# A change to a kernel

A Trainium2 kernel in raw Bass. Each change is traced through the code before it is run; then its result is given, and at the end why.

## The inputs

From the reference program:

~~~python
D_MODEL = 1024
BATCH = 1
SEQ = 512
DEPTH = 1
N_META = 16
BLOCK_Q = 128
RMS_EPS = 1e-6
FOX_HEADS = 8
FOX_HEAD_DIM = 64
FOX_WIDTH = FOX_HEADS * FOX_HEAD_DIM
FORGET_BIAS_INIT = 3.0
MLA_HEADS = 8
MLA_Q_RANK = 384
MLA_KV_RANK = 256
MLA_NOPE_DIM = 64
MLA_ROPE_DIM = 32
MLA_QK_DIM = MLA_NOPE_DIM + MLA_ROPE_DIM
MLA_V_DIM = 64
MLA_WIDTH = MLA_HEADS * MLA_V_DIM
ROPE_THETA = 10000.0
MIX_WIDTH = FOX_WIDTH + MLA_WIDTH
IN_SPLITS = [FOX_WIDTH, FOX_WIDTH, FOX_WIDTH, FOX_HEADS, MLA_Q_RANK, MLA_KV_RANK, MLA_ROPE_DIM]
IN_OFFSETS = [sum(IN_SPLITS[:i + 1]) for i in range(len(IN_SPLITS) - 1)]
IN_COLS = sum(IN_SPLITS)
N_GROUPS = 4
EXPERTS_PER_GROUP = 8
N_EXPERTS = N_GROUPS * EXPERTS_PER_GROUP
TOP_K = 2
D_EXPERT = 256
kernel_name = "hymba_fox_mla_hier_moe"
_drawn_inputs = setup_inputs
def setup_inputs(seed: int = 0) -> dict:
    key = jax.random.key(seed)
    ks = jax.random.split(key, 24)
    f32 = jnp.float32
    def nrm(k, shape, scale):
        return jax.random.normal(k, shape, f32) * scale
    def gain(k, shape):
        return 1.0 + 0.02 * jax.random.normal(k, shape, f32)
    return {
        "x": nrm(ks[0], (BATCH, SEQ, D_MODEL), 1.0),
        "meta_tokens": nrm(ks[1], (N_META, D_MODEL), 1.0),
        "g_attn": gain(ks[2], (DEPTH, D_MODEL)),
        "w_in": nrm(ks[3], (DEPTH, D_MODEL, IN_COLS), D_MODEL ** -0.5),
        "b_f": FORGET_BIAS_INIT + 0.1 * jax.random.normal(ks[4], (DEPTH, FOX_HEADS), f32),
        "g_fox_q": gain(ks[5], (DEPTH, FOX_HEAD_DIM)),
        "g_fox_k": gain(ks[6], (DEPTH, FOX_HEAD_DIM)),
        "g_q_lat": gain(ks[7], (DEPTH, MLA_Q_RANK)),
        "w_uq": nrm(ks[8], (DEPTH, MLA_Q_RANK, MLA_HEADS * MLA_QK_DIM), MLA_Q_RANK ** -0.5),
        "g_kv_lat": gain(ks[9], (DEPTH, MLA_KV_RANK)),
        "w_ukv": nrm(ks[10], (DEPTH, MLA_KV_RANK, MLA_HEADS * (MLA_NOPE_DIM + MLA_V_DIM)), MLA_KV_RANK ** -0.5),
        "g_mla_q": gain(ks[11], (DEPTH, MLA_QK_DIM)),
        "g_mla_k": gain(ks[12], (DEPTH, MLA_QK_DIM)),
        "g_fox_out": gain(ks[13], (DEPTH, FOX_WIDTH)),
        "g_mla_out": gain(ks[14], (DEPTH, MLA_WIDTH)),
        "w_o": nrm(ks[15], (DEPTH, MIX_WIDTH, D_MODEL), MIX_WIDTH ** -0.5),
        "g_ffn": gain(ks[16], (DEPTH, D_MODEL)),
        "w_group": nrm(ks[17], (DEPTH, D_MODEL, N_GROUPS), D_MODEL ** -0.5),
        "b_group": nrm(ks[18], (DEPTH, N_GROUPS), 0.01),
        "w_expert": nrm(ks[19], (DEPTH, D_MODEL, N_EXPERTS), D_MODEL ** -0.5),
        "b_expert": nrm(ks[20], (DEPTH, N_EXPERTS), 0.01),
        "w1": nrm(ks[21], (DEPTH, N_EXPERTS, D_MODEL, D_EXPERT), D_MODEL ** -0.5),
        "w3": nrm(ks[22], (DEPTH, N_EXPERTS, D_MODEL, D_EXPERT), D_MODEL ** -0.5),
        "w2": nrm(ks[23], (DEPTH, N_EXPERTS, D_EXPERT, D_MODEL), D_EXPERT ** -0.5),
    }
def setup_inputs(seed=0):
    import zlib
    import numpy as np
    out = dict(_drawn_inputs(seed))
    spreads = {}
    factors = {'g_fox_q': 2.904,
     'g_fox_k': 3.538,
     'g_q_lat': 3.333,
     'g_kv_lat': 2.785,
     'g_mla_q': 3.109,
     'g_mla_k': 3.626,
     'g_fox_out': 2.803,
     'g_mla_out': 3.446,
     'g_ffn': 3.317,
     'b_group': 6.445,
     'b_expert': 4.269}
    for name, (base, spread) in spreads.items():
        noise = np.random.default_rng([zlib.crc32(name.encode()), seed]).standard_normal(out[name].shape)
        drawn = base * np.exp(spread * noise) if base else spread * noise
        out[name] = __import__('jax').numpy.asarray(drawn.astype(out[name].dtype))
    for name, factor in factors.items():
        out[name] = (out[name] * factor).astype(out[name].dtype)
    return out
~~~

## The kernel

This version passes the check below. Parts that the changes do not touch are left out, as marked.

~~~python
from contextlib import ExitStack
import concourse.bass as bass
from concourse import mybir
F32 = mybir.dt.float32
F32R = mybir.dt.float32r
BF16 = mybir.dt.bfloat16
I32 = mybir.dt.int32
U32 = mybir.dt.uint32
ALU = mybir.AluOpType
ACT = mybir.ActivationFunctionType
X = mybir.AxisListType.X
P = 128
# ... lines 13 to 19 left out
NT = SEQ // P
# ... lines 21 to 23 left out
H = 8
# ... lines 25 to 74 left out
def build(nc, a, out, slots=SLOTS):
# ... lines 76 to 87 left out
    UNITS = H * NT
    MLA_TILES = list(reversed(range(NT)))
    LAST = NT - 1
    with ExitStack() as ctx:
# ... lines 92 to 102 left out
        def new(name, shape, dt=F32):
            n = 1
            for s in shape[1:]:
                n *= s
            return place(name, shape, dt, region(n * (2 if dt == BF16 else 4)))
# ... lines 108 to 140 left out
        mixn = place("mixn", [P, DK, P], F32, tail)
        mixT = place("mixT", [P, DK, P], F32, tail + 4096)
# ... lines 143 to 173 left out
        ident = new("ident", [P, P])
# ... lines 175 to 178 left out
        before = new("before", [P, P], BF16)
# ... lines 180 to 183 left out
        g_mix = new("g_mix_c", [P, DK])
# ... lines 185 to 200 left out
        rinv = [new(f"rinv{b}", [P, H]) for b in range(2)]
# ... lines 202 to 223 left out
        esels = new("esels", [P, NT, 2])
        wt = new("wt", [P, 8])
        gexp = new("gexp", [P, NG])
        coef = new("coef", [P, NT, 2])
        pos_t = new("pos_t", [P, NT, 2], I32)
        pos_y = new("pos_y", [P, NT, 2], I32)
        tok = new("tok", [P, NT], I32)
        iota_i = new("iota_i", [P, NE], I32)
        iota_f = new("iota_f", [P, NE])
        zero_i = new("zero_i", [P, P], I32)
        idx = new("idx", [slots, NE], I32)
        fb_idx = new("fb_idx", [slots, 1], I32)
# ... lines 236 to 242 stand in the diff
            return ps[:, b:b + 2, :].rearrange("p a n -> p (a n)")[:, 0:n]
        u2_rows = nc.dram_tensor("u2_rows", [SEQ, D], F32).ap()
        table = nc.dram_tensor("table", [SEQ * NE, 1], I32).ap()
        MAIN = NE * slots
        REST = SEQ - slots
        y_rows = nc.dram_tensor("y_rows", [MAIN + NE * REST, D], F32).ap()
        consts_in, masks_made, vecs_made = sem("consts_in"), sem("masks_made"), sem("vecs_made")
        ident_made, early_in, late_in = sem("ident_made"), sem("early_in"), sem("late_in")
        eps_made, dve_gf = sem("eps_made"), sem("dve_gf")
        x_in = [sem(f"x_in{t}") for t in range(NT + 1)]
        win_in = {b: sem(f"win_in_{b}") for b in BLOCK_ORDER}
# ... lines 254 to 268 left out
        pv_done, sums_inv, o_done = sem("pv_done"), sem("sums_inv"), sem("o_done")
        mix_squares, mix_inv, mix_made, mix_turned, mix_out = (sem("mix_squares"), sem("mix_inv"), sem("mix_made"),
                                                    sem("mix_turned"), sem("mix_out"))
        logits_read = sem("logits_read")
        last_mix_root, last_mix_inv = sem("last_mix_root"), sem("last_mix_inv")
        last_h_root, last_h_inv = sem("last_h_root"), sem("last_h_inv")
        wo_done, h_made, h_squares, h_inv, u2_made = (sem("wo_done"), sem("h_made"), sem("h_squares"), sem("h_inv"),
                                                    sem("u2_made"))
        u2_stored = [sem(f"u2_stored{b}") for b in range(2)]
        u2_turned, u2_out, logits_done = sem("u2_turned"), sem("u2_out"), sem("logits_done")
# ... lines 279 to 310 left out
        def unit(g):
            return (g // NT, g % NT) if g < UNITS else (g % H, MLA_TILES[(g - UNITS) // H])
        AHEAD = [3, 2]
        MISC = 3
        ACCUM = 4
        def score_bank(g):
            i = unit(g)[1]
            if g < UNITS:
                return NT if i == NT - 1 else (g // NT * (NT - 1) + i) % NT
            return (g - UNITS) % 3 * 2 if i == NT - 1 else (g - UNITS - H) % 3
        def banks_of(g):
            return {score_bank(g), score_bank(g) + (unit(g)[1] == NT - 1)}
        def bank_user_before(g):
            return max((f for f in range(g) if banks_of(f) & banks_of(g)), default=-1)
        def output_apart(g):
            return g >= UNITS and unit(g)[1] == NT - 1
        def output_place(g):
            return ps[:, 6 + g % 2, P:P + HD] if output_apart(g) else ps[:, score_bank(g), P:P + HD]
        def unit_keys(g):
            return META + P * (unit(g)[1] + 1)
        def unit_scores(g):
# ... lines 332 to 338 stand in the diff
            def step(instruction):
                count[0] += 1
                instruction.then_inc(signal, 1)
                eng.wait_ge(signal, count[0])
            return step
        def turn_freed(eng, n):
            if n < 2:
                return
            u = turns[n - 2]
            if by_act(u):
                eng.wait_ge(turn_act, sum(by_act(v) for v in turns[:n - 1]))
# ... lines 350 to 360 left out
        def _(sp):
# ... lines 362 to 369 left out
            with nc.allow_non_contiguous_dma("router weights, 36 columns"):
# ... lines 371 to 387 left out
            for p, i in enumerate(MLA_TILES):
                sp.wait_ge(u2_made, p + 1)
                if i == MLA_TILES[LAST]:
# ... lines 391 to 436 left out
        def _(pool):
            step = stepper(pool, pool_step)
            step(pool.memset(ident[:, :], 0.0))
            pool.affine_select(out=ident[:, :], in_=ident[:, :], compare_op=ALU.not_equal, fill=1.0, base=0,
                               pattern=[[-1, P]], channel_multiplier=1).then_inc(ident_made, 1)
            with nc.allow_non_contiguous_dma("small vectors"):
# ... lines 443 to 455 left out
                late_const(g_mix[:, 0:DK // 2], a["g_fox_out"][0].rearrange("(p k) -> p k", k=DK // 2))
                late_const(g_mix[:, DK // 2:], a["g_mla_out"][0].rearrange("(p k) -> p k", k=DK // 2))
# ... lines 458 to 467 left out
            step(pool.memset(tri[:, :], 1.0))
            pool.affine_select(out=tri[:, :], in_=tri[:, :], compare_op=ALU.is_ge, fill=0.0, base=0,
                               pattern=[[1, P]], channel_multiplier=-1).then_inc(masks_made, 1)
            step(pool.memset(before[:, :], 1.0))
            pool.affine_select(out=before[:, :], in_=before[:, :], compare_op=ALU.is_ge, fill=0.0, base=-1,
                               pattern=[[1, P]], channel_multiplier=-1).then_inc(masks_made, 1)
            pool.memset(ones[:, :], 1.0).then_inc(masks_made, 1)
            pool.memset(onesb[:, :], 1.0).then_inc(masks_made, 1)
            pool.iota(tok[:, :], pattern=[[P, NT]], base=0, channel_multiplier=1).then_inc(masks_made, 1)
            step(pool.iota(iota_i[:, :], pattern=[[1, NE]], base=0, channel_multiplier=0))
            pool.tensor_copy(iota_f[:, :], iota_i[:, :]).then_inc(masks_made, 1)
# ... lines 479 to 495 stand in the diff
            def h_inverse(p):
                pool.wait_ge(h_squares, p + 1)
                inverse_root(p % 2, 2, 1.0 / D).then_inc(h_inv, 1)
            def scatter(p):
                t = MLA_TILES[p]
                pool.wait_ge(pos_made, p + 1)
                for k in range(2):
                    pool.indirect_dma_start(
                        out=table, out_offset=bass.IndirectOffsetOnAxis(ap=pos_t[:, t, k:k + 1].bitcast(U32), axis=0),
                        in_=tok[:, t:t + 1], in_offset=None).then_inc(table_filled, 16)
            pool.wait_ge(table_zeroed, 16)
            mix_inverse(0)
# ... lines 508 to 516 stand in the diff
            pool.dma_start(idx[:, :], table_by_rank[0:slots, :]).then_inc(idx_in, 16)
            pool.wait_ge(idx_in, 16)
            for b in range(2):
                pool.wait_ge(u2_stored[b], 16 * NT // 2)
            for e in range(NE):
                if e >= 2:
                    pool.wait_ge(xt_done, e - 1)
                pool.indirect_dma_start(
                    out=xg[e % 2][:, :, :].rearrange("p k n -> p (k n)"), out_offset=None, in_=u2_rows,
                    in_offset=bass.IndirectOffsetOnAxis(ap=idx[:, e:e + 1].bitcast(U32), axis=0)
                ).then_inc(xg_in[e % 2], 16)
            def fetch_outputs(source):
# ... lines 529 to 566 left out
        def _(act):
# ... lines 568 to 572 left out
            def w_high(b):
# ... lines 574 to 577 left out
                for k0 in range(0, DK, DK // 2):
                    act.activation(w_hi[b][:, k0:k0 + DK // 2, :], w_in[b][:, k0:k0 + DK // 2, :], ACT.Copy
# ... lines 580 to 608 left out
            for n, u in enumerate(units):
# ... lines 610 to 619 left out
                elif b in ("k", "q"):
# ... lines 621 to 628 left out
                elif b == "ckv" or t != MT:
# ... lines 630 to 652 left out
            def mix_square(n):
                p, half = divmod(n, 2)
                act.wait_ge(o_done, UNITS + (H * (p + 1) if half else 0))
                if n >= 2:
                    act.wait_ge(mix_turned, n - 1)
                k0 = half * DK // 2
                act.activation(mixn[:, k0:k0 + DK // 2, :].rearrange("p k n -> p (k n)"),
                               o_all[:, MLA_TILES[p], half * FOX:(half + 1) * FOX], ACT.Square,
                               accum_out=ss[half][:, 0:1]).then_inc(mix_squares, 1)
            def mix_scale(n):
                p, half = divmod(n, 2)
                if p == LAST and half:
                    act.wait_ge(last_mix_inv, 1)
                else:
                    act.wait_ge(mix_inv, n + 1)
                k0 = half * DK // 2
                act.activation(mixn[:, k0:k0 + DK // 2, :],
                               o_all[:, MLA_TILES[p], half * FOX:(half + 1) * FOX]
                               .rearrange("p (n k) -> p k n", k=DK // 2),
                               ACT.Copy, scale=rinv[half][:, 0:1]).then_inc(mix_made, 1)
            def h_square(p):
                act.wait_ge(h_made, p + 1)
                if p >= 2:
                    act.wait_ge(u2_stored[p % 2], 16 * (p // 2))
                    act.wait_ge(u2_turned, 2 * (p - 1))
                act.activation(u2n[p % 2][:, :, :].rearrange("p k n -> p (k n)"), x[:, MLA_TILES[p], :],
                               ACT.Square, accum_out=ss[p % 2][:, 2:3]).then_inc(h_squares, 1)
# ... lines 680 to 685 left out
            def h_scale(p):
                if p == LAST:
                    act.wait_ge(last_h_inv, 1)
                else:
                    act.wait_ge(h_inv, p + 1)
                act.activation(u2n[p % 2][:, :, :], x[:, MLA_TILES[p], :].rearrange("p (n k) -> p k n", k=DK),
                               ACT.Copy, scale=rinv[p % 2][:, 2:3]).then_inc(u2_made, 1)
            def route_exps(p):
                act.wait_ge(gmax_made, p + 1)
                act.activation(gexp[:, :], lg[:, 0:NG], ACT.Exp, bias=wt[:, 0:1],
                               accum_out=wt[:, 1:2]).then_inc(gexp_made, 1)
                act.wait_ge(gap_made, p + 1)
                act.activation(wt[:, 4:5], wt[:, 3:4], ACT.Exp).then_inc(gap_exp, 1)
# ... lines 699 to 715 stand in the diff
                def exp(g):
                    act.wait_ge(maxed, g + 1)
                    act.activation(probs[g % PROBS][:, 0:unit_keys(g)], unit_scores(g), ACT.Exp,
                                   bias=nmax[g % PROBS][:, :], accum_out=psums[g % PROBS][:, :]).then_inc(exped, 1)
                def copy_meta(g):
                    act.wait_ge(pm_turned, g + 1)
                    act.activation(pT[g % 2][0:META, NT, :], ps[0:META, score_bank(g), 0:P], ACT.Copy
                                   ).then_inc(pm_copied, 1)
                def output(g):
                    h, i = unit(g)
                    act.wait_ge(pv_done, g + 1)
                    act.wait_ge(sums_inv, g + 1)
                    c = ph * FOX + h * HD
                    act.activation(o_all[:, i, c:c + HD], output_place(g), ACT.Copy,
                                   scale=prinv[g % 2][:, :]).then_inc(o_done, 1)
                for g in range(g0, g0 + AHEAD[ph]):
                    exp(g)
                for g in range(g0, g0 + UNITS):
# ... lines 734 to 736 left out
                    if g + AHEAD[ph] < g0 + UNITS:
# ... lines 738 to 742 left out
                output(g0 + UNITS - 1)
# ... lines 744 to 774 left out
            mix_square(2 * NT - 1)
            last_root(1, 0, 1.0 / FOX, mix_squares, 2 * NT, last_mix_root)
            mix_scale(2 * NT - 1)
            route_exps(LAST - 1)
            load_root_table()
            h_square(LAST)
            last_root(LAST % 2, 2, 1.0 / D, h_squares, NT, last_h_root)
            h_scale(LAST)
            route_exps(LAST)
# ... lines 784 to 830 left out
        def _(dve):
# ... lines 832 to 841 left out
            def w_low(b):
                for q in range(2):
                    k0 = q * DK // 2
                    dve.wait_ge(w_hi_made, 2 * split_order.index(b) + q + 1)
                    dve.tensor_tensor(w_lo[b][:, k0:k0 + DK // 2, :], w_in[b][:, k0:k0 + DK // 2, :],
                                      w_hi[b][:, k0:k0 + DK // 2, :].bitcast(F32), ALU.subtract
                                      ).then_inc(w_lo_made, 1)
            for j, t in enumerate(TOKEN_TILES):
# ... lines 850 to 852 left out
                step(dve.reciprocal(rinv[j % 2][0:r, 0:1], root[j % 2][0:r, 0:1]))
                dve.tensor_scalar(xs[j % 2][0:r, :, :], src, rinv[j % 2][0:r, 0:1], None, ALU.mult
# ... lines 855 to 858 left out
                for q in range(2):
                    k0 = q * DK // 2
                    ins = dve.tensor_tensor(
                        u_full[:, k0:k0 + DK // 2, cols(t)],
                        ps[:, 4 + 2 * (j % 2) + q, 0:DK // 2 * r].rearrange("p (k n) -> p k n", k=DK // 2),
                        g_attn[:, k0:k0 + DK // 2].unsqueeze(2).to_broadcast([P, DK // 2, r]), ALU.mult)
# ... lines 865 to 892 left out
            for n, u in enumerate(units):
# ... lines 894 to 896 left out
                if b == "ffcq":
# ... lines 898 to 900 left out
                    ins = dve.tensor_tensor(ff[0:r, t, :], bank[:, 0:H], bf_b[0:r, :], ALU.add)
                    if t == MT:
                        ins.then_inc(unit_freed, 1)
                    elif t == NT - 1:
                        ins.then_inc(ff_in, 1)
                if u in stage_no:
                    m = stage_no[u]
                    k = root_no[u]
                    if u in head_no:
                        hn = head_no[u]
                        dve.wait_ge(squares_made, hn + 1)
                        dve.tensor_reduce(ss[k % 2][0:r, :],
                                          sq[hn % 2][0:r, 0:FOX].rearrange("p (h c) -> p h c", h=H), X,
                                          ALU.add).then_inc(sums_made, 1)
                    dve.wait_ge(roots_made, k + 1)
                    w = H if u in head_no else 1
                    step(dve.reciprocal(rinv[k % 2][0:r, 0:w], root[k % 2][0:r, 0:w]))
                    if m >= 2:
                        dve.wait_ge(turned, turn_no[staged[m - 2]] + 1)
                    if u in head_no:
                        st = st_fox[m % 2]
                        dve.tensor_tensor(st[0:r, :, 0:HD], bank.rearrange("p (h c) -> p h c", h=H),
                                          rinv[k % 2][0:r, :].unsqueeze(2).to_broadcast([r, H, HD]), ALU.mult
# ... lines 924 to 928 left out
                    else:
# ... lines 930 to 932 left out
                        dve.tensor_scalar(st_lat[m % 2][0:r, 0:kk, :],
                                          bank[:, c0:c0 + w].rearrange("p (n k) -> p k n", k=kk),
                                          rinv[k % 2][0:r, 0:1], None, ALU.mult).then_inc(staged_done, 1)
# ... lines 936 to 940 left out
                                             op0=ALU.min, op1=ALU.subtract).then_inc(logf_made, 1)
                if u == ("v", NT - 1):
                    empty_turn(("cum", 0))
                if n >= 1 and units[n - 1] in stage_no and not by_act(units[n - 1]):
                    empty_turn(units[n - 1])
                if t == NT - 1 and b in ("ffcq", "v", "k"):
                    w_low(BLOCK_ORDER[BLOCK_ORDER.index(b) + 2])
            empty_turn(units[-1])
            def gained(dst, half, bank, gain, signal):
                k0 = half * DK // 2
                dve.tensor_tensor(
# ... lines 952 to 962 stand in the diff
                                  ).then_inc(h_made, 1)
            def u2_empty(p, half, bank=MISC):
                dve.wait_ge(u2_turned, 2 * p + half + 1)
                if p >= 1:
                    dve.wait_ge(logits_done, p)
                gained(u2T, half, bank, g_ffn, u2_out)
            def choose_group(p):
                dve.wait_ge(logits_done, p + 1)
                bank = router_bank(p)
                dve.tensor_tensor(lg[:, 0:NG], ps[:, bank, 0:NG], b_route[:, 0:NG], ALU.add)
                dve.tensor_tensor(lg[:, 8:8 + NE], ps[:, bank, NG:ROUTE], b_route[:, NG:], ALU.add
                                  ).then_inc(logits_read, 1)
                dve.wait_ge(logits_read, p + 1)
# ... lines 976 to 982 left out
                step(dve.tensor_reduce(within[:, :], gprod[:, :, :], X, ALU.add))
                step(dve.max(etop[:, :], within[:, :]))
                dve.tensor_tensor(wt[:, 3:4], etop[:, 1:2], etop[:, 0:1], ALU.subtract).then_inc(gap_made, 1)
            def choose_experts(p):
                i = MLA_TILES[p]
                step(dve.max_index(eidx[:, :], etop[:, :], within[:, :]))
                step(dve.tensor_copy(esel[:, :], eidx[:, 0:2]))
                dve.tensor_scalar(gf[:, 1:2], gf[:, 0:1], float(EPG), None, ALU.mult).then_inc(dve_gf, 1)
                dve.wait_ge(dve_gf, p + 1)
                step(dve.tensor_scalar(esels[:, i, :], esel[:, :], gf[:, 1:2], None, ALU.add))
                for k in range(2):
                    ins = dve.tensor_scalar(ehots[:, i, k, :], iota_f[:, :], esels[:, i, k:k + 1], None,
                                            ALU.is_equal)
                step(ins)
                dve.tensor_tensor(picks[:, i, :], ehots[:, i, 0, :], ehots[:, i, 1, :], ALU.add
                                  ).then_inc(picks_made, 1)
            def weigh(p):
                i = MLA_TILES[p]
                dve.wait_ge(gexp_made, p + 1)
                dve.wait_ge(gap_exp, p + 1)
                step(dve.tensor_scalar(wt[:, 5:6], wt[:, 4:5], 1.0, None, ALU.add))
                step(dve.tensor_tensor(wt[:, 6:7], wt[:, 5:6], wt[:, 1:2], ALU.mult))
                step(dve.reciprocal(coef[:, i, 0:1], wt[:, 6:7]))
                step(dve.tensor_tensor(coef[:, i, 1:2], coef[:, i, 0:1], wt[:, 4:5], ALU.mult))
            def positions(p):
                i = MLA_TILES[p]
                dve.wait_ge(ranked, p + 1)
                step(dve.tensor_tensor(rprod[:, :, :], ehots[:, i, :, :],
                                       ps[:, MISC, 0:NE].unsqueeze(1).to_broadcast([P, 2, NE]), ALU.mult))
                step(dve.tensor_reduce(ranks_all[:, i, :], rprod[:, :, :], X, ALU.add))
                dve.scalar_tensor_tensor(out=pos_t[:, i, :], in0=ranks_all[:, i, :], scalar=float(NE),
                                         in1=esels[:, i, :], op0=ALU.mult, op1=ALU.add)
# ... lines 1015 to 1037 stand in the diff
                    dve.wait_ge(scored, g + 1)
                    dve.tensor_reduce(nmax[g % PROBS][:, :], unit_scores(g), X, ALU.max, negate=True
                                      ).then_inc(maxed, 1)
                for g in range(g0, g0 + AHEAD[ph]):
                    row_max(g)
                for g in range(g0, g0 + UNITS):
                    chunks = unit(g)[1] + 1
                    dve.wait_ge(p_turned, g + 1)
                    dve.tensor_copy(pT[g % 2][:, 0:chunks, :].rearrange("p c n -> p (c n)"),
                                    ps[:, 6 + g % 2, 0:P * chunks]).then_inc(p_copied, 1)
                    if g >= 2:
                        dve.wait_ge(o_done, g - 1)
# ... lines 1050 to 1052 left out
                    if g + AHEAD[ph] < g0 + UNITS:
                        row_max(g + AHEAD[ph])
            attend(0)
            def rotate(dst1, dst2, a1, a2, cos, sin, tmp):
# ... lines 1057 to 1061 left out
                return dve.tensor_tensor(dst2, tmp[2], tmp[3], ALU.add)
# ... lines 1063 to 1067 left out
            for n, (kind, t) in enumerate(up_units):
# ... lines 1069 to 1072 left out
                if kind == "kv":
                    step(dve.tensor_reduce(ss[n % 2][0:r, :],
                                           sq[n % 2][0:r, 0:H * NOPE].rearrange("p (h c) -> p h c", h=H), X, ALU.add))
                    dve.tensor_scalar(ss[n % 2][0:r, :], ss[n % 2][0:r, :], kr_ss[0:r, t:t + 1], None, ALU.add
                                      ).then_inc(up_sums, 1)
                else:
                    dve.tensor_reduce(ss[n % 2][0:r, :], sq[n % 2][0:r, :].rearrange("p (h c) -> p h c", h=H), X,
                                      ALU.add).then_inc(up_sums, 1)
                dve.wait_ge(up_roots, n + 1)
                step(dve.reciprocal(rinv[n % 2][0:r, :], root[n % 2][0:r, :]))
                if n >= 2:
                    dve.wait_ge(up_turned, n - 1)
                if kind == "kv":
                    kv = pair(b0, KVUP)[0:r, :].rearrange("p (h c) -> p h c", h=H)
                    dve.tensor_tensor(st[0:r, :, NOPE:], krr[0:r, t, :].unsqueeze(1).to_broadcast([r, H, ROPE]),
                                      rinv[n % 2][0:r, :].unsqueeze(2).to_broadcast([r, H, ROPE]), ALU.mult)
                    dve.tensor_tensor(st[0:r, :, 0:NOPE], kv[:, :, 0:NOPE],
                                      rinv[n % 2][0:r, :].unsqueeze(2).to_broadcast([r, H, NOPE]), ALU.mult
                                      ).then_inc(up_staged, 1)
                else:
                    hh = H // 2
                    step(dve.tensor_tensor(
                        st[:, :, :].rearrange("p (j h) c -> p j h c", j=2),
                        ps[:, b0:b0 + 2, 0:QUP // 2].rearrange("p j (h c) -> p j h c", h=hh),
                        rinv[n % 2][:, :].rearrange("p (j h) -> p j h", j=2).unsqueeze(3)
                        .to_broadcast([P, 2, hh, MQK]), ALU.mult))
                    step(dve.tensor_tensor(rope_g[:, :, :], st[:, :, NOPE:],
                                           gr_q[:, :].unsqueeze(1).to_broadcast([P, H, ROPE]), ALU.mult))
                    rotate(st[:, :, NOPE:NOPE + HALF], st[:, :, NOPE + HALF:], rope_g[:, :, 0:HALF],
                           rope_g[:, :, HALF:], rope_cs[:, t, 0:HALF].unsqueeze(1).to_broadcast([P, H, HALF]),
                           rope_cs[:, t, HALF:].unsqueeze(1).to_broadcast([P, H, HALF]),
                           [rope_t[:, j, :, :] for j in range(4)]).then_inc(up_staged, 1)
# ... lines 1105 to 1118 stand in the diff
            choose_experts(LAST)
            positions(LAST)
            dve.wait_ge(counted, 1)
            step(dve.tensor_reduce(most[:, :], ps[:, 0, 0:NE], X, ALU.max))
            dve.tensor_scalar(over[:, :], most[:, :], float(slots), None, ALU.is_gt).then_inc(over_made, 1)
            weigh(LAST)
            def dve_turned(it, s, first):
                e = it * RING + s
                b = s % 2
                dve.wait_ge(xt_done, e + 1)
                if not first or s >= 2:
                    dve.wait_ge(h13_done, e - 1)
# ... lines 1131 to 1158 left out
            with dve.If(tripped > 0):
                dve.tensor_scalar(late[:, 0, :, :], ranks_all[:, :, :], float(slots), None, ALU.is_ge)
                step(dve.tensor_scalar(late[:, 1, :, :], esels[:, :, :], float(REST - slots), float(MAIN - slots),
                                       ALU.mult, ALU.add))
                step(dve.tensor_tensor(late[:, 0, :, :], late[:, 0, :, :], late[:, 1, :, :], ALU.mult))
                step(dve.scalar_tensor_tensor(out=late[:, 1, :, :], in0=esels[:, :, :], scalar=float(slots),
                                              in1=ranks_all[:, :, :], op0=ALU.mult, op1=ALU.add))
                dve.tensor_tensor(pos_y[:, :, :], late[:, 0, :, :], late[:, 1, :, :], ALU.add).then_inc(fb_pos, 1)
# ... lines 1167 to 1179 left out
            for t in range(NT):
                for k in range(2):
# ... lines 1182 to 1185 left out
                    ins = dve.scalar_tensor_tensor(out=x[:, t, :], in0=yg[n % 4][:, :],
                                                   scalar=coef[:, t, k:k + 1], in1=x[:, t, :], op0=ALU.mult,
                                                   op1=ALU.add)
# ... lines 1189 to 1193 left out
        def _(pe):
# ... lines 1195 to 1199 left out
            def turn(u):
# ... lines 1201 to 1216 left out
                if b == "x":
                    j = TOKEN_TILES.index(t)
                    pe.wait_ge(xs_made, j + 1)
                    for k in range(DK):
                        q, kk = divmod(k, DK // 2)
                        ins = pe.transpose(ps[:, b0 + q, kk * r:(kk + 1) * r], xs[j % 2][0:r, k, :],
                                           ident[0:r, 0:r])
# ... lines 1224 to 1227 left out
                if b in ("k", "q"):
                    for h in range(H):
                        ins = pe.transpose(pair(b0, H * r)[0:FOX_AUG, h * r:(h + 1) * r], st_fox[m % 2][0:r, h, :],
                                           ident[0:r, 0:r])
                else:
                    for k in range(KVRK if b == "ckv" else QRK):
                        ins = pe.transpose(ps[:, b0, k * r:(k + 1) * r], st_lat[m % 2][0:r, k, :],
                                           ident[0:r, 0:r])
                ins.then_inc(turned, 1)
            def project(u):
# ... lines 1238 to 1245 left out
                done = 2 * split_order.index(b)
                for p, (ua, wa) in enumerate(((uT_hi, w_hi), (uT_lo, w_hi), (uT_hi, w_lo))):
                    for k in range(DK):
                        if k % (DK // 2) == 0 and t == MT and p != 1:
                            pe.wait_ge(w_lo_made if p else w_hi_made, done + k // (DK // 2) + 1)
                        elif k == 0 and b == "q" and t == 0 and p != 1:
                            pe.wait_ge(w_lo_made if p else w_hi_made, done + 2)
                        ins = pe.matmul(ps[0:rows(t), n % 4, 0:w], ua[:, k, cols(t)], wa[b][:, k, 0:w],
                                        start=(k == 0 and p == 0), stop=(k == DK - 1 and p == 2))
                ins.then_inc(projected, 1)
            for what, u in steps:
                if u == steps[-1][1] and what == "turn":
# ... lines 1258 to 1274 stand in the diff
                half = n % 2
                if n >= 2 and not half:
                    pe.wait_ge(h_made, n // 2)
                for k in range(half * DK // 2, (half + 1) * DK // 2):
                    ins = pe.matmul(ps[:, ACCUM + q, :], mixT[:, k, :], wo_chunk(k)[:, q * 512:(q + 1) * 512],
                                    start=(k == 0), stop=(k == DK - 1))
                if q == 1:
                    ins.then_inc(wo_done, 1)
            def turn_u2(p, half, bank=MISC):
                pe.wait_ge(u2_made, p + 1)
                if bank == MISC:
                    if half:
# ... lines 1287 to 1292 stand in the diff
                ins.then_inc(u2_turned, 1)
            def router(p):
                pe.wait_ge(u2_out, 2 * p + 2)
                for k in range(DK):
                    ins = pe.matmul(ps[:, router_bank(p), 0:ROUTE], u2T[:, k, :], w_route[:, k, :],
                                    start=(k == 0), stop=(k == DK - 1))
# ... lines 1299 to 1306 stand in the diff
                    pe.matmul(ps[:, MISC, 0:NE], onesb[:, :], picks[:, MLA_TILES[s], :], start=(s == 0),
                              stop=False)
                pe.matmul(ps[:, MISC, 0:NE], before[:, :], picks[:, MLA_TILES[p], :], start=(p == 0), stop=True
                          ).then_inc(ranked, 1)
            def between(p, h):
# ... lines 1312 to 1339 stand in the diff
                def score(g):
                    h, i = unit(g)
                    b0, n = score_bank(g), unit_keys(g)
                    q = qT[0:depth, h, i * P:(i + 1) * P]
                    user = bank_user_before(g)
                    if user >= g0:
                        if output_apart(user):
                            pe.wait_ge(pm_copied, user + 1)
                        else:
                            pe.wait_ge(o_done, user + 1)
                    for c0 in range(0, n, 512):
# ... lines 1351 to 1357 left out
                def turn_probs(g):
                    pe.wait_ge(exped, g + 1)
                    if g >= 2:
                        pe.wait_ge(p_copied, g - 1)
                        if output_apart(g - 2):
                            pe.wait_ge(o_done, g - 1)
                    pr = probs[g % PROBS]
                    pe.transpose(ps[0:META, score_bank(g), 0:P], pr[:, 0:META], ident[:, :]
                                 ).then_inc(pm_turned, 1)
                    for c in range(unit(g)[1] + 1):
                        ins = pe.transpose(ps[:, 6 + g % 2, c * P:(c + 1) * P],
                                           pr[:, META + c * P:META + (c + 1) * P], ident[:, :])
# ... lines 1370 to 1385 left out
                for g in range(g0, g0 + UNITS):
# ... lines 1387 to 1391 left out
                    if g + AHEAD[ph] < g0 + UNITS:
                        score(g + AHEAD[ph])
                apply(g0 + UNITS - 1)
# ... lines 1395 to 1401 left out
            pe.wait_ge(o_done, UNITS)
            pe.wait_ge(p_copied, UNITS)
            def turn_up(n):
# ... lines 1405 to 1409 left out
                for h in range(H):
                    ins = pe.transpose(pair(4 + 2 * (n % 2), H * r)[0:MQK, h * r:(h + 1) * r],
                                       st_mla[n % 2][0:r, h, :], ident[0:r, 0:r])
# ... lines 1413 to 1417 left out
                    pe.wait_ge(up_staged, n - 1)
                    pe.wait_ge(up_vals, min(n - 1, len(TOKEN_TILES)))
                src, w, kk, nn = (ckvT, w_ukv, KVRK, KVUP // 2) if kind == "kv" else (cqT, w_uq, QRK, QUP // 2)
                for j in range(2):
                    for k in range(kk):
                        ins = pe.matmul(ps[0:r, b0 + j, 0:nn], src[:, k, cols(t)], w[:, k, j * nn:(j + 1) * nn],
                                        start=(k == 0), stop=(k == kk - 1))
                ins.then_inc(up_done, 1)
                if n >= 1:
                    turn_up(n - 1)
            turn_up(NU - 1)
# ... lines 1429 to 1439 stand in the diff
            ranks(LAST)
            for s in range(NT):
                ins = pe.matmul(ps[:, 0, 0:NE], onesb[:, :], picks[:, s, :], start=(s == 0), stop=(s == NT - 1))
            ins.then_inc(counted, 1)
            def turn_rows(bank, src):
                for k in range(DK):
                    ins = pe.transpose(ps[:, bank, k * slots:(k + 1) * slots], src[:, k, :], ident[0:slots, 0:slots])
                return ins
            def first_products(bank, w, src):
                for j in range(2):
                    for m in range(FK):
# ... lines 1451 to 1485 left out
            def pe_expert(it, s, first=False, last=False):
# ... lines 1487 to 1489 left out
                elif not last:
# ... lines 1491 to 1493 left out
                elif not first:
# ... lines 1495 to 1545 left out
~~~

## The check

Each version is built for the chip and then run in the instruction-level simulator with its race detector on. The run must end, and the outputs must be finite and agree with the reference within bounds. A version can fail by a data race, a semaphore race, a deadlock, NaN or inf, wrong values, a read of memory that it has not written, or a refusal by the build. The simulator fills memory that was never written with NaN and refuses most reads of bytes that still belong to an earlier tile. The race detector takes semaphore waits and drains, with what follows from them, as order. Queue order serves between TensorE's matmuls and transposes, except in the row-tile case below; on another engine it does not order a compute instruction's write after an earlier compute instruction's read, whatever the distance. It also counts as data races, when nothing orders them, two engines on one PSUM bank and 32-partition quadrant, reads included; two matmuls from different row tiles of one tiling mode into one bank and quadrant; and two Pool instructions in which different Q7 cores both read or both write the same 16 partitions, the cores being counted from each operand's start partition. A wait on an engine's compute instruction covers its earlier compute instructions. Most reads of SBUF or PSUM bytes last written under another tensor's name are refused, padding included.

## Change 1, to the kernel above

~~~diff
--- before.py
+++ after.py
@@ -236,7 +236,7 @@
         most = new("most", [P, 1])
         eps_c = new("eps_c", [P, 1])
         over = new("over", [P, 1], I32)
-        newton = new("newton", [P, 3])
+        newton = new("newton", [P, 4])
         assert end[0] <= 229344
         ps = ctx.enter_context(nc.psum_tensor("ps", [P, 8, 512], F32))
         def pair(b, n):
@@ -332,7 +332,7 @@
             n = unit_keys(g)
             return pair(score_bank(g), n) if n > 512 else ps[:, score_bank(g), 0:n]
         def router_bank(p):
-            return MISC if p < LAST else 2
+            return MISC if p < LAST - 1 else 2
         split_order = BLOCK_ORDER
         def stepper(eng, signal):
             count = [0]
@@ -479,17 +479,17 @@
             step(pool.memset(zero_i[:, :], 0))
             pool.dma_start(table.rearrange("(p n) o -> p (n o)", p=P), zero_i[:, :]).then_inc(table_zeroed, 16)
             def inverse_root(b, c, scale):
-                mean, y, t = newton[:, 0:1], newton[:, 1:2], newton[:, 2:3]
+                mean, y, t, mean_half = (newton[:, j:j + 1] for j in range(4))
                 step(pool.tensor_scalar(mean, ss[b][:, c:c + 1], scale, EPS, ALU.mult, ALU.add))
-                step(pool.tensor_scalar(y.bitcast(I32), mean.bitcast(I32), -0.5, float(0x5f3759df), ALU.mult,
-                                        ALU.add))
+                pool.tensor_scalar(y.bitcast(I32), mean.bitcast(I32), -0.5, float(0x5f3759df), ALU.mult, ALU.add)
+                step(pool.tensor_scalar(mean_half, mean, -0.5, None, ALU.mult))
                 for n in range(3):
-                    step(pool.tensor_tensor(t, y, y, ALU.mult))
-                    step(pool.tensor_tensor(t, t, mean, ALU.mult))
-                    step(pool.tensor_scalar(t, t, -0.5, 1.5, ALU.mult, ALU.add))
+                    step(pool.tensor_scalar(t, y, y, mean_half, ALU.mult, ALU.mult))
+                    to = rinv[b][:, c:c + 1] if n == 2 else y
+                    ins = pool.tensor_scalar(to, t, 1.5, y, ALU.add, ALU.mult)
                     if n < 2:
-                        step(pool.tensor_tensor(y, y, t, ALU.mult))
-                return pool.tensor_tensor(rinv[b][:, c:c + 1], y, t, ALU.mult)
+                        step(ins)
+                return ins
             def mix_inverse(n):
                 pool.wait_ge(mix_squares, n + 1)
                 inverse_root(n % 2, 0, 1.0 / FOX).then_inc(mix_inv, 1)
@@ -508,9 +508,9 @@
             for p in range(1, NT):
                 mix_inverse(2 * p - 1)
                 mix_inverse(2 * p)
+                h_inverse(p - 1)
                 if p >= 2:
                     scatter(p - 2)
-                h_inverse(p - 1)
             scatter(LAST - 1)
             scatter(LAST)
             pool.wait_ge(table_filled, 2 * NT * 16)
@@ -699,17 +699,17 @@
             def between(p, h):
                 if h == 0 and p >= 1:
                     mix_square(2 * p - 1)
-                if h == 1 and p >= 1:
+                if h == 2 and p >= 1:
                     mix_scale(2 * p - 1)
-                if h == 1 and p >= 2:
+                if h == 3:
+                    mix_square(2 * p)
+                if h == 5:
+                    mix_scale(2 * p)
+                    if p >= 1:
+                        h_square(p - 1)
+                if h == 6 and p >= 2:
                     route_exps(p - 2)
-                if h == 2:
-                    mix_square(2 * p)
-                if h == 3:
-                    mix_scale(2 * p)
-                if h == 4 and p >= 1:
-                    h_square(p - 1)
-                if h == 5 and p >= 1:
+                if h == 7 and p >= 1:
                     h_scale(p - 1)
             def attend(ph):
                 g0 = ph * UNITS
@@ -952,11 +952,11 @@
                     dst[:, k0:k0 + DK // 2, :], ps[:, bank, :].rearrange("p (k n) -> p k n", k=DK // 2),
                     gain[:, k0:k0 + DK // 2].unsqueeze(2).to_broadcast([P, DK // 2, P]), ALU.mult
                 ).then_inc(signal, 1)
-            def mix_empty(n, bank=MISC):
+            def mix_empty(n):
                 dve.wait_ge(mix_turned, n + 1)
                 if n >= 2:
                     dve.wait_ge(wo_done, n - 1)
-                gained(mixT, n % 2, bank, g_mix, mix_out)
+                gained(mixT, n % 2, MISC, g_mix, mix_out)
             def residual(p):
                 dve.wait_ge(wo_done, 2 * p + 2)
                 dve.tensor_tensor(x[:, MLA_TILES[p], :], x[:, MLA_TILES[p], :], pair(ACCUM, D), ALU.add
@@ -1015,23 +1015,23 @@
                 dve.scalar_tensor_tensor(out=pos_y[:, i, :], in0=esels[:, i, :], scalar=float(slots),
                                          in1=ranks_all[:, i, :], op0=ALU.mult, op1=ALU.add).then_inc(pos_made, 1)
             def between(p, h):
-                if h == 0 and p == 1:
-                    mix_empty(0)
-                if h == 0 and p >= 2:
+                if h == 0 and p >= 1:
+                    mix_empty(2 * p - 2)
+                if h in (1, 2) and p >= 2:
+                    u2_empty(p - 2, h - 1)
+                if h == 3 and p >= 1:
+                    mix_empty(2 * p - 1)
+                if h == 4 and p >= 2:
                     choose_group(p - 2)
-                if h == 1 and p >= 2:
-                    choose_experts(p - 2)
-                if h == 2 and p >= 1:
-                    mix_empty(2 * p - 1)
-                if h == 3 and p >= 2:
-                    positions(p - 2)
-                if h == 4 and p >= 1:
-                    mix_empty(2 * p)
+                if h == 5 and p >= 1:
                     residual(p - 1)
                 if h == 6 and p >= 2:
+                    choose_experts(p - 2)
+                if h == 6 and p == LAST:
+                    mix_empty(2 * p)
+                if h == 7 and p >= 2:
+                    positions(p - 2)
                     weigh(p - 2)
-                if h in (6, 7) and p >= 1:
-                    u2_empty(p - 1, h - 6)
             def attend(ph):
                 g0 = ph * UNITS
                 def row_max(g):
@@ -1105,14 +1105,16 @@
             attend(1)
             dve.wait_ge(last_mix_root, 1)
             dve.reciprocal(rinv[1][:, 0:1], root[1][:, 0:1]).then_inc(last_mix_inv, 1)
-            mix_empty(2 * NT - 1, bank=0)
+            for half in range(2):
+                u2_empty(LAST - 1, half, bank=half)
+            mix_empty(2 * NT - 1)
             choose_group(LAST - 1)
             choose_experts(LAST - 1)
+            residual(LAST)
             positions(LAST - 1)
-            weigh(LAST - 1)
-            residual(LAST)
             dve.wait_ge(last_h_root, 1)
             dve.reciprocal(rinv[LAST % 2][:, 2:3], root[LAST % 2][:, 2:3]).then_inc(last_h_inv, 1)
+            weigh(LAST - 1)
             for half in range(2):
                 u2_empty(LAST, half, bank=half)
             choose_group(LAST)
@@ -1258,17 +1260,21 @@
                     unit_emptied(pe, len(units) - 4)
                     keep_warm((len(units) - 4) % 4, 14)
                 turn(u) if what == "turn" else project(u)
-            def turn_mix(n, bank=MISC):
+            def turn_mix(n):
                 pe.wait_ge(mix_made, n + 1)
-                if n in (1, 2):
-                    pe.wait_ge(mix_out, n)
-                elif bank == MISC and n % 2 and n >= 3:
-                    pe.wait_ge(logits_read, n // 2)
-                elif bank == MISC and n >= 4:
+                if n == 1:
+                    pe.wait_ge(mix_out, 1)
+                elif n in (3, 5):
+                    pe.wait_ge(u2_out, n - 1)
+                elif n in (4, 7):
                     pe.wait_ge(pos_made, n // 2 - 1)
+                elif n == 2:
+                    pe.wait_ge(mix_out, 2)
+                elif n == 6:
+                    pe.wait_ge(logits_read, 2)
                 k0 = n % 2 * DK // 2
                 for k in range(DK // 2):
-                    ins = pe.transpose(ps[:, bank, k * P:(k + 1) * P], mixn[:, k0 + k, :], ident[:, :])
+                    ins = pe.transpose(ps[:, MISC, k * P:(k + 1) * P], mixn[:, k0 + k, :], ident[:, :])
                 ins.then_inc(mix_turned, 1)
             def out_project(n, q):
                 pe.wait_ge(mix_out, n + 1)
@@ -1287,6 +1293,8 @@
                         pe.wait_ge(u2_out, 2 * p + 1)
                     else:
                         pe.wait_ge(mix_out, 2 * p + 3)
+                elif p == LAST - 1:
+                    pe.wait_ge(o_done, 2 * UNITS - 1)
                 k0 = half * DK // 2
                 for k in range(DK // 2):
                     ins = pe.transpose(ps[:, bank, k * P:(k + 1) * P], u2n[p % 2][:, k0 + k, :], ident[:, :])
@@ -1299,8 +1307,8 @@
                 ins.then_inc(logits_done, 1)
             def ranks(p):
                 pe.wait_ge(picks_made, p + 1)
-                if p < LAST - 1:
-                    pe.wait_ge(mix_out, 2 * p + 4)
+                if p == LAST - 2:
+                    pe.wait_ge(mix_out, 2 * LAST + 1)
                 elif p == LAST:
                     pe.wait_ge(pos_made, p)
                 for s in range(p):
@@ -1312,28 +1320,27 @@
                 if p == 0:
                     return
                 if h == 0:
-                    if p == 1:
-                        turn_mix(0)
-                    else:
-                        router(p - 2)
+                    turn_mix(2 * p - 2)
                 if h == 1 and p == 1:
                     pe.wait_ge(wo_in, 48)
                     pe.wait_ge(route_in, 32)
-                    for q in range(2):
-                        out_project(0, q)
-                if h == 2:
+                if h in (1, 2):
+                    if p >= 2:
+                        turn_u2(p - 2, h - 1)
+                    out_project(2 * p - 2, h - 1)
+                if h == 3:
                     turn_mix(2 * p - 1)
-                if h == 3:
+                if h == 4 and p >= 2:
+                    router(p - 2)
+                if h in (4, 5):
+                    out_project(2 * p - 1, h - 4)
+                if h == 6 and p == LAST:
+                    turn_mix(2 * p)
+                if h == 7:
                     if p >= 2:
                         ranks(p - 2)
-                    out_project(2 * p - 1, 0)
-                if h == 4:
-                    turn_mix(2 * p)
-                    out_project(2 * p - 1, 1)
-                if h in (5, 6):
-                    out_project(2 * p, h - 5)
-                if h in (6, 7):
-                    turn_u2(p - 1, h - 6)
+                    if p == LAST:
+                        out_project(2 * p, 0)
             def attend(ph):
                 g0 = ph * UNITS
                 depth = FOX_AUG if ph == 0 else MQK
@@ -1429,11 +1436,14 @@
             pe.wait_ge(up_vals, len(TOKEN_TILES))
             pe.wait_ge(up_out, NU)
             attend(1)
+            for half in range(2):
+                turn_u2(LAST - 1, half, bank=half)
+            out_project(2 * LAST, 1)
+            turn_mix(2 * NT - 1)
             router(LAST - 1)
-            turn_mix(2 * NT - 1, bank=0)
             out_project(2 * NT - 1, 0)
+            out_project(2 * NT - 1, 1)
             ranks(LAST - 1)
-            out_project(2 * NT - 1, 1)
             for half in range(2):
                 turn_u2(LAST, half, bank=half)
             router(LAST)
~~~

### Trace

1. Hunks in order.
- `newton` grows from 3 to 4 columns.
- `router_bank` gives MISC (bank 3) for p = 0, 1 and bank 2 for p = 2, 3.
- `inverse_root` (Pool) uses `mean_half` and pointer scalars and has fewer steps.
- The Pool loop moves `h_inverse(p - 1)` ahead of `scatter(p - 2)`.
- ACT `between` re-times the mix, h and route work over h.
- DVE `mix_empty` loses its bank argument and always reads MISC; DVE `between` and the DVE tail are re-ordered.
- PE `turn_mix` always writes MISC and has new waits; `turn_u2` gains an `o_done` wait; `ranks` has a new wait.
- PE `between` and the PE tail are re-ordered.

2. Space: `newton` gains 4 bytes before any rounding by `region`. The total cannot be formed from the printed lines, and the growth is small.

3. Pool Newton. Does the unstepped write of `y` reach its reader? The following `step(... mean_half ...)` waits on a later Pool instruction, which covers the earlier one. Then t = y·y·(-mean/2) and (t + 1.5)·y is the Newton step. `y` and `mean_half` are [P,1] scalars in SBUF. The returned instruction reads t and y; the next call first writes only `mean` and steps before t or y is rewritten. Closed.

4. Pool order for p = 2: inverses 3 and 4, `h_inverse(1)`, `scatter(0)`. `scatter(0)` waits `pos_made` 1, which DVE raises at (2,7). ACT `h_scale(1)` at (2,7) needs `h_inv` 2, now produced before that wait. No cycle here.

5. ACT and PE at p = 1, for deadlock. `mix_square(1)` at h0, then `mix_scale(1)` at h2, PE `turn_mix(1)` and DVE `mix_empty(1)` at h3, `out_project(1, 0)` and `(1, 1)` at h4 and h5, `residual(0)` at DVE h5, ACT `h_square(0)` at h5. `mix_square(2)` at h3 waits `mix_turned` 1, raised at PE h0. The chain moves forward. At p = 3, `turn_mix(6)` at h6 waits `logits_read` 2, raised by DVE `choose_group(1)` at h4, and `mix_empty(6)` follows at DVE h6. `ranks(1)` at h7 waits `mix_out` 7 and `picks_made` 2, both from DVE h6. No cycle appears in the printed waits.

6. Users of MISC in PE order: tm0, tm1, tm2, u2(0,0), u2(0,1), tm3, router 0, ranks 0, tm4, u2(1,0), u2(1,1), tm5, router 1, tm6, ranks 1, tm7, ranks 2, ranks 3. Each needs the previous contents read by DVE first.
- tm1 waits `mix_out` 1 and tm2 waits `mix_out` 2.
- u2(0,0) waits `mix_out` 3, and u2(0,1) waits `u2_out` 1.
- tm3 waits `u2_out` 2.
- ranks 0 waits `picks_made` 1, which follows `choose_group(0)` on DVE with its `logits_read` wait.
- tm4 waits `pos_made` 1; u2(1,0) waits `mix_out` 5; tm5 waits `u2_out` 4; tm6 waits `logits_read` 2; ranks 1 waits `mix_out` 7.
- tm7 waits `pos_made` 2; ranks 2 waits `picks_made` 3, which comes after `mix_empty(7)` in DVE's tail; ranks 3 waits `pos_made` 3.

Router 0 and router 1 remain.

7. Router 0 follows tm3. `router` waits only `pe.wait_ge(u2_out, 2 * p + 2)`, that is 2, which DVE raised in `u2_empty(0, 1)` at (2,2). The tm3 contents are read later, by `mix_empty(3)` at DVE (2,3), which raises `mix_out` 4. In PE `between` at h = 4, `router(p - 2)` stands before `out_project(2p - 1, 0)`, whose `pe.wait_ge(mix_out, n + 1)` is the wait for 4. So nothing inside `between` orders router 0's write of `ps[:, 3, 0:36]` after DVE's read of the whole of bank 3. Before the change `router` followed `turn_u2` in the bank, and its `u2_out` wait was the right one.

8. Do the attention waits close it? Call the unit at (2,h) "h".
- `turn_probs(4)` needs `exped` for unit 4, hence `maxed` for unit 4. With AHEAD 2, DVE issues that row max at the end of its iteration 2, before `mix_empty(3)`.
- Its `p_copied` wait reaches only unit 2.
- `apply` runs one unit behind, as the call after the loop suggests. Even if `apply(3)` precedes `between`, a wait on `p_copied` for unit 3 reaches the copy at the top of DVE's iteration 3, and the only gap where `between` can sit (lines 1050 to 1052) is after that copy.
- `score(5)` in PE iteration 3 waits `o_done` for unit 2, the previous user of its bank, hence `sums_inv` of unit 2.
- `score(6)` would reach unit 3, but it is printed after the left-out lines that hold `between`.

The five left-out PE lines are not seen. With the natural content, `turn_probs(g)`, `between` and `apply(g - 1)`, no wait covers DVE iteration 3's `between`.

9. ACT gives no other path: `mix_square` waits `mix_turned`, `mix_scale` waits `mix_inv`, and neither carries `mix_out`. Router 1 at (3,4) repeats the fault: it waits `u2_out` 4 while `mix_empty(5)`, raising `mix_out` 6, may still be reading.

10. Consequence: a TensorE write and a VectorE read touch one bank in all four quadrants, unordered. The Trainium skill's PSUM page says such access is not arbitrated and raises a collision error. A late DVE read could also take logits for mix values in columns 0 to 35.

11. Tail. `turn_u2(2, half, bank=half)` waits `o_done` 2·UNITS − 1, covering unit 30 in bank 1 and unit 29 in bank 0. Bank 2 holds the last unit (23 % 3 = 2). `router(2)` waits `u2_out` 6, which DVE raises after `last_mix_root`, and ACT issues that root after the last output. `turn_u2(3, ...)` writes banks 0 and 1 after `out_project(7, ...)` waited `mix_out` 8, later on DVE than `u2_empty(2, ...)`. These close.

12. Weighing: no deadlock or illegal operand was found. The one gap is `router` at (2,4) and (3,4) overwriting MISC with no wait on the preceding `mix_empty`. A race detector that orders by semaphores should report it whatever the timing, and before any wrong output is compared. The forecast is a data race on PSUM bank 3; the remaining doubt is the left-out loop lines.

Verdict before the run: it fails with a data race (chance of passing: 8 in 100).

### Result

The version failed with a data race.

~~~text
PsumBankConflict: PSUM bank conflict (core 0): DVE READ(ps) and the earlier PE WRITE(ps) both use PSUM bank 3, partitions 0-31, and nothing orders them: the earlier instruction is PE instruction #1442 and engine DVE is only synchronized with PE instructions through #1430.
Prior Instruction I-4905 :  PE Matmult out=[dt.float32@ps_set+1536:[[4096, 128], [1, 36]]] in=[dt.float32@w_route_170_set+108:[[288, 128], [1, 36]], dt.float32@u2T_85_set+384:[[1024, 128], [1, 128]]] start_tensor_calc=False stop_tensor_calc=False tile_size=(128, 128) tile_position=(0, 0) 
Current Instruction I-2562 : DVE TensorTensor wait:S[wo_done]>=2 out=[dt.float32@mixT_82_set+512:[[1024, 128], [1, 512]]] in=[dt.float32@ps_set+1536:[[4096, 128], [1, 512]], dt.float32@g_mix_c_136_set+4:[[8, 128], [1, 4], [0, 128]]] op=AluOpType.mult  update:S[mix_out]++1
~~~

## Trying a fix

Step 7 found this fault. PE #1442 is `router(0)` writing 36 columns of bank 3; the DVE read with `wo_done` at 2 is `mix_empty(3)`. `router` must wait `mix_out` 4; step 9's `router(1)` must likewise wait for 6. Guarding the function covers both.

~~~diff
--- before.py
+++ after.py
@@ -1301,4 +1301,6 @@
                 ins.then_inc(u2_turned, 1)
             def router(p):
+                if p < LAST - 1:
+                    pe.wait_ge(mix_out, 2 * p + 4)
                 pe.wait_ge(u2_out, 2 * p + 2)
                 for k in range(DK):
~~~

The new counts are 4 and 6, raised by `mix_empty(3)` and `mix_empty(5)` after their reads of bank 3. `out_project(2 * p - 1, 0)`, next in `between`, already waits for the same counts, and on DVE `mix_empty(3)` and `mix_empty(5)` at h = 3 stand before the `choose_group` at h = 4 that waits for that router, so no new deadlock is expected. Routers 2 and 3 use bank 2 and stay unguarded. The other printed hand-overs of bank 3 close, as do the tail banks; the remaining risk is a later fault resting on left-out lines. Chance of passing: 88 in 100.

The patched version passed the check.

The patch cures the fault: the check passes with the router waiting for the bank's reader. The pass does not test the count of 6 for router 1 apart from the count of 4 for router 0; by the printed code both are needed. It leaves the order of the work on each engine as the change made it. The patched version was not run on a chip.

## Why change 1 failed

The deciding rule is stated by the check and the message: two engines' accesses to one PSUM bank and quadrant, reads included, need an order. In the kernel before the change `router` followed `turn_u2` in the bank, so its `u2_out` wait covered the last reader.

A chip is exposed too: the Trainium skill's PSUM page says the hardware neither arbitrates nor stalls, and colliding reads return wrong data.

The trace in hindsight. The forecast was right, by the right cause; steps 7 and 9 decided it and hold. Step 8 rested partly on left-out PE loop lines for where `between` and `apply` stand; the message settles that doubt for router 0, since it says that nothing orders the two accesses. Step 9's second fault, router 1 against `mix_empty(5)`, was not reported in the first run; the patched version has the wait for it, `mix_out` 6. That the rest of the re-timing, steps 3 to 6 and 11, is sound for the check is settled by the patched version, which differs only in the added wait.

To carry over. When re-timing work that shares one PSUM bank, list the bank's users in the new order and check that each access is ordered, by its own wait or through others, against every other engine's access to the same bank and quadrant; a wait that suited the old predecessor may not cover the new one.
